# A change to a kernel

A Trainium2 kernel in raw Bass. Each change is traced through the code before it is run; then its result is given, and at the end why.

## The inputs

From the reference program:

~~~python
D_MODEL = 1024
BATCH = 1
SEQ = 2048
DEPTH = 1
GRID_W = 64
CTX_LEN = 256
D_HG = 512
HG_HEADS = 4
HG_DK = D_HG // HG_HEADS
HG_DV = HG_DK
HG_CHUNK = 64
D_RW = D_MODEL - D_HG
RW_HEAD = 64
RW_HEADS = D_RW // RW_HEAD
RW_DECAY_LORA = 32
RW_AAA_LORA = 32
RW_GATE_LORA = 96
HG_COLS = 5 * D_HG
RW_COLS = 3 * D_RW + 2 * RW_DECAY_LORA + RW_AAA_LORA + RW_GATE_LORA
D_IN = HG_COLS + RW_COLS
N_GROUPS = 8
EXPERTS_PER_GROUP = 8
N_EXPERTS = N_GROUPS * EXPERTS_PER_GROUP
TOP_K_INNER = 2
D_EXPERT = 512
MOE_BLOCK = 128
N_MOD = 6
DN_ALPHA = (2.0 * DEPTH) ** 0.25
DN_BETA = (8.0 * DEPTH) ** -0.25
LN_EPS = 1e-5
HEAD_NORM_EPS = 1e-6
RW_GN_EPS = 64e-5
RW_DECAY_SCALE = math.exp(-0.5)
kernel_name = "hybrid_hgrn2_rwkv7_hmoe_dit_block"
~~~

The reference program's inputs, by name, type and shape:

~~~text
x: float32 [1, 2048, 1024]
c: float32 [1, 1024]
ctx: float32 [1, 256, 1024]
c_ctx: float32 [1024]
w_mod: float32 [1, 1024, 6144]
b_mod: float32 [1, 6144]
w_in: float32 [1, 1024, 4288]
w_out: float32 [1, 1024, 1024]
hg_lb_logits: float32 [2, 2, 512]
hg_norm_w: float32 [1, 512]
rw_mu: float32 [1, 1728]
rw_w0: float32 [1, 2, 512]
rw_w_decay2: float32 [1, 2, 32, 512]
rw_a0: float32 [1, 512]
rw_w_a2: float32 [1, 32, 512]
rw_w_g2: float32 [1, 96, 512]
rw_k_k: float32 [1, 512]
rw_k_a: float32 [1, 512]
rw_r_k: float32 [1, 8, 64]
rw_gn_w: float32 [1, 512]
rw_gn_b: float32 [1, 512]
ln1_g: float32 [1, 1024]
ln1_b: float32 [1, 1024]
ln2_g: float32 [1, 1024]
ln2_b: float32 [1, 1024]
moe_w_group: float32 [1, 1024, 8]
moe_b_group: float32 [1, 8]
moe_w_router: float32 [1, 1024, 64]
moe_b_router: float32 [1, 8, 8]
moe_w_gate: float32 [1, 64, 1024, 512]
moe_w_up: float32 [1, 64, 1024, 512]
moe_w_down: float32 [1, 64, 512, 1024]
~~~

## The kernel

This version passes the check below. Parts that the changes do not touch are left out, as marked.

~~~python
import itertools
import math
from contextlib import ExitStack
import concourse.bass as bass
from concourse import mybir
F32 = mybir.dt.float32
I32 = mybir.dt.int32
U32 = mybir.dt.uint32
ALU = mybir.AluOpType
ACT = mybir.ActivationFunctionType
AX = mybir.AxisListType
P = 128
D = 1024
KD = D // P
LAT = 2048
CTX = 256
GRID_W = 64
GROUP = 256
NG = (CTX + LAT) // GROUP
D_HG = 512
HH = 4
# ... lines 22 to 25 left out
GATE_LORA = 96
D_IN = 5 * D_HG + 3 * D_RW + 3 * LORA + GATE_LORA
HG_STEPS = (CTX + LAT) // 128
RW_C = 64
RW_STEPS = (CTX + LAT) // RW_C
N_EXP = 64
N_GRP = 8
D_EXP = 512
# ... lines 34 to 36 left out
N_TILES = LAT // P
# ... lines 38 to 44 left out
class Order:
    def __init__(self, eng, sem):
        self.eng, self.sem, self.per, self.g, self.k = eng, sem, 0, 0, 0
# ... lines 48 to 50 left out
    def link(self, ins):
        self.count(ins)
        self.eng.wait_ge(self.sem, self.g * self.per + self.k)
# ... lines 54 to 57 left out
        self.per = self.k
# ... lines 59 to 82 left out
class Modulation:
    def __init__(self, nc, m, S, A, K, area):
        self.nc, self.A, self.S, self.K = nc, A, S, K
# ... lines 86 to 114 left out
        A, S, s = self.A, self.S, self.s
# ... lines 116 to 120 left out
    def pads(self, sp):
        A, S, s = self.A, self.S, self.s
# ... lines 123 to 127 left out
        sp.dma_start(S["rw_lat"][:, :, 0:GRID_W].rearrange("t p w -> p t w"), zv).then_inc(s["pads_stored"], 16)
        sp.dma_start(S["rw_lat"][:, :, GRID_W + LAT:].rearrange("t p w -> p t w"), zv).then_inc(s["pads_stored"], 16)
# ... lines 130 to 147 left out
    def store(self, pool):
        s = self.s
        pool.wait_ge(s["rows_added"], 8)
        for j in range(4):
            pool.dma_start(self.places(self.S["mod"])[j][:, 1:3], self.row[32 * j:32 * j + 2]).then_inc(s["rows_stored"], 16)
# ... lines 153 to 187 left out
    def dve_columns(self, dve, cols, ready):
# ... lines 189 to 192 left out
        halves = lambda t, r, j: t[:, r, j, :].rearrange("p (b c) -> p b c", b=2)
# ... lines 194 to 205 left out
    def pe(self, pe, b):
        nc, s = self.nc, self.s
        if b == 0:
            pe.wait_ge(s["silu_done"], 1)
        elif b == 1:
            pe.wait_ge(s["part_copied"], 4)
        else:
            pe.wait_ge(s["rows_added"], 4)
        for k in range(KD):
            if k % 2 == 0:
                pe.wait_ge(self.got[k // 2], 32 * (b + 1))
            for j in range(4):
                mm = nc.tensor.matmul(self.acc[32 * j:32 * j + 2, :], self.cs[:, k, :], self.w[:, k, j * 512:(j + 1) * 512],
                                      start=(k == 0), stop=(k == KD - 1))
        mm.then_inc(s["part_done"], 1)
# ... lines 221 to 226 left out
def wait(eng, sem, value):
    if not isinstance(value, int) or value > 0:
        eng.wait_ge(sem, value)
def masks(nc, m, K):
# ... lines 231 to 236 left out
    iota_done, vo, act_consts_ready = m.sem("iota_done"), m.sem("dve_order"), m.sem("act_consts_ready")
# ... lines 238 to 277 left out
RW_CTX = CTX // RW_C
# ... lines 279 to 284 left out
def level_views(tile, d, level):
    half = 1 << level
    v = tile.rearrange("p h (b m) -> p (h b) m", m=2 * half)
    lo, hi = v[:, :, 0:half], v[:, :, half:2 * half]
# ... lines 289 to 291 left out
class HgrnScan:
    def __init__(self, nc, m, S, K):
        self.nc, self.S, self.K = nc, S, K
# ... lines 295 to 314 left out
        self.s = {n: sem(n) for n in names.split()}
    def sync(self, sp, n, u):
        s, S = self.s, self.S
# ... lines 318 to 321 left out
    def act(self, act, n, u):
# ... lines 323 to 354 left out
        for d in range(2 if full else 0):
            yield HG_OUT + 0.05 * d + 0.02
            act.wait_ge(s["out_done"], 2 * m + d + 1)
            wait(act, s[f"stored{d}"], 16 * m)
            nc.scalar.activation(self.ob[d][:], self.po[:], ACT.Copy).then_inc(s["out_copied"], 1)
            act.wait_ge(s["out_copied"], 2 * m + d + 1)
            act.dma_start(self.S["hg_o"][d, bass.ds(n, 1)].rearrange("n p (h e) -> p (n h) e", h=HH), self.ob[d][:]).then_inc(s[f"stored{d}"], 16)
# ... lines 362 to 438 left out
    def dve(self, dve, n, u):
# ... lines 440 to 475 left out
        for time, kind, t in order if full else ():
            yield time
# ... lines 478 to 492 left out
def rw_projection(nc, A, S, K):
    with ExitStack() as ctx:
# ... lines 495 to 499 left out
        rstd = m.sb("rstd", [P, 2])
        hT = [m.sb(f"hT{b}", [P, KD, GROUP]) for b in range(2)]
        cols = m.sb("mod_cols", [P, 2, 2, KD])
        ro = [m.sb(f"rw_out{b}", [P, 14, GROUP]) for b in range(2)]
# ... lines 504 to 510 stand in the diff
        mod = Modulation(nc, m, S, A, K, K["w_hg"])
        outs = [(5 * D_HG + j * P, P) for j in range(12)] + [(5 * D_HG + 12 * P, GATE_LORA), (5 * D_HG + 12 * P + GATE_LORA, GATE_LORA)]
        NO = len(outs)
        dead = lambda g, o: isinstance(g, int) and g == 0 and (o < 4 or o == NO - 1)
        with nc.Block() as block:
            @block.sync
            def _(sp):
                def load_x(g, b):
                    if not (isinstance(g, int) and g < 2):
                        sp.wait_ge(s["turned"], 4 * (g - 1))
                    for u in range(2):
                        src = A["ctx"][0, u * P:(u + 1) * P, :] if isinstance(g, int) and g == 0 else A["x"][0, bass.ds((g - 1) * GROUP + u * P, P), :]
# ... lines 523 to 527 left out
                for b, (lo, hi) in enumerate(blocks):
                    if b == 1:
                        load_x(1, 1)
                    for k in range(KD):
                        sp.dma_start(w_in[:, k, lo - 5 * D_HG:hi - 5 * D_HG], A["w_in"][0, k * P:(k + 1) * P, lo:hi]).then_inc(w_loaded[b], 16)
# ... lines 533 to 538 left out
                sp.wait_ge(mod.s["part_done"], 3)
                for k in range(KD):
                    sp.dma_start(K["w_hg"][:, k, :], A["w_in"][0, k * P:(k + 1) * P, 0:5 * D_HG]).then_inc(s["hg_w_loaded"], 16)
                with sp.Fori(2, NG // 2) as i:
                    load_x(2 * i + 1, 1)
# ... lines 544 to 549 stand in the diff
                    for u in range(2):
                        pool.wait_ge(s["stats_ready"], 2 * g + u + 1)
                        nc.gpsimd.tensor_tensor(rstd[:, u:u + 1], mv[:, u, 1:2], K["half"][:, 0:1], ALU.pow).then_inc(s["rstd_ready"], 1)
                def stores(g, b):
                    pool.wait_ge(s["hT_ready_act"], 8 * g + 8)
                    pool.wait_ge(s["hT_ready_dve"], 8 * g + 8)
                    pool.dma_start(S["hT"][bass.ds(g, 1)].rearrange("n p k t -> p (n k) t"), hT[b][:]).then_inc(s[f"hT_stored{b}"], 16)
                    if not (isinstance(g, int) and g == NG - 1):
                        norm(g + 1)
                    pool.wait_ge(s["act_freed"], 7 * g + 7)
                    pool.wait_ge(s["dve_freed"], 7 * g + 7)
                    ctx_group = isinstance(g, int) and g == 0
                    for lo, hi, rows in ((4, 12, P), (12, 13, GATE_LORA)) if ctx_group else ((0, 12, P), (12, 14, GATE_LORA)):
                        dst = S["rw_ctx"] if ctx_group else S["rw_lat"]
                        off = 1 if ctx_group else g * GROUP - GROUP + GRID_W
                        pool.dma_start(dst[lo:hi, 0:rows, bass.ds(off, GROUP)].rearrange("t p c -> p t c"),
                                       ro[b][0:rows, lo:hi, :]).then_inc(s[f"rw_stored{b}"], 16)
                mod.pool(pool)
                norm(0)
                stores(0, 0)
                with pool.Fori(0, NG // 2 - 1) as i:
                    for b in range(2):
# ... lines 572 to 582 stand in the diff
                def turn(g, b, half, row):
                    act.wait_ge(s["cols_ready"], 1)
                    if not (isinstance(g, int) and g < 2):
                        act.wait_ge(s["product_done"], NO * (g - 1))
                        act.wait_ge(s[f"hT_stored{b}"], 16 * half)
                    for k in range(KD):
                        if k % 4 == 0:
                            act.wait_ge(s["turned"], 4 * g + k // 4 + 1)
                        nc.scalar.activation(hT[b][:, k, 0:P], tp[k // 4][:, (k % 4) * P:(k % 4 + 1) * P], ACT.Identity,
                                             bias=cols[:, row, 0, k:k + 1], scale=cols[:, row, 1, k:k + 1]).then_inc(s["hT_ready_act"], 1)
                def outputs(g, b, half):
                    for o in range(1, NO, 2):
                        act.wait_ge(s["product_done"], NO * g + o + 1)
                        if o == 1 and not (isinstance(g, int) and g < 2):
                            act.wait_ge(s[f"rw_stored{b}"], 32 * half)
                        if dead(g, o):
                            act.sem_inc(s["act_freed"], 1)
                            continue
                        width = outs[o][1]
                        nc.scalar.activation(ro[b][0:width, o, :], mp[1][0:width, 0:GROUP], ACT.Copy).then_inc(s["act_freed"], 1)
# ... lines 603 to 609 left out
                with act.Fori(1, NG // 2) as i:
# ... lines 611 to 616 left out
            def _(dve):
# ... lines 618 to 632 left out
                def turn(g, b, half, row):
                    if not (isinstance(g, int) and g < 2):
                        dve.wait_ge(s["product_done"], NO * (g - 1))
                        dve.wait_ge(s[f"hT_stored{b}"], 16 * half)
                    for k in range(KD):
                        if k % 4 == 0:
                            dve.wait_ge(s["turned"], 4 * g + 2 + k // 4 + 1)
                        nc.vector.tensor_scalar(hT[b][:, k, P:2 * P], tp[2 + k // 4][:, (k % 4) * P:(k % 4 + 1) * P],
                                                cols[:, row, 1, k:k + 1], cols[:, row, 0, k:k + 1],
                                                ALU.mult, ALU.add).then_inc(s["hT_ready_dve"], 1)
                def outputs(g, b, half):
                    for o in range(0, NO, 2):
                        dve.wait_ge(s["product_done"], NO * g + o + 1)
                        if o == 0 and not (isinstance(g, int) and g < 2):
                            dve.wait_ge(s[f"rw_stored{b}"], 32 * half)
                        if dead(g, o):
                            dve.sem_inc(s["dve_freed"], 1)
                            continue
                        width = outs[o][1]
                        nc.vector.tensor_copy(ro[b][0:width, o, :], mp[0][0:width, 0:GROUP]).then_inc(s["dve_freed"], 1)
                def ahead(g, b, half, row):
# ... lines 654 to 656 left out
                    if isinstance(g, int) and g == 0:
                        mod.dve_copy(dve)
                        mod.dve_columns(dve, cols, s["cols_ready"])
                        dve.wait_ge(s["cols_ready"], 1)
# ... lines 661 to 676 left out
            def _(pe):
                def turn(g, b):
                    for u in range(2):
                        pe.wait_ge(s["normed"], 2 * g + u + 1)
                        if not (isinstance(g, int) and g == 0):
                            pe.wait_ge(s["hT_ready_act"], 8 * g)
                            pe.wait_ge(s["hT_ready_dve"], 8 * g)
# ... lines 684 to 688 left out
                def products(g, b):
                    pe.wait_ge(s["hT_ready_act"], 8 * g + 8)
                    pe.wait_ge(s["hT_ready_dve"], 8 * g + 8)
                    for o, (c0, width) in enumerate(outs):
# ... lines 693 to 700 left out
                        for k in range(KD):
                            mm = nc.tensor.matmul(mp[o % 2][0:width, 0:GROUP], w_in[:, k, c0 - 5 * D_HG:c0 - 5 * D_HG + width], hT[b][:, k, :],
# ... lines 703 to 709 left out
                products(0, 0)
                mod.pe(pe, 1)
                turn(2, 0)
                products(1, 1)
                mod.pe(pe, 2)
                with pe.Fori(1, NG // 2) as i:
                    turn(2 * i + 1, 1)
                    products(2 * i, 0)
                    turn(2 * i + 2, 0)
                    products(2 * i + 1, 1)
                products(NG - 1, 0)
# ... lines 721 to 726 left out
class HgProjection:
    def __init__(self, nc, m, S, K):
        self.nc, self.S, self.K = nc, S, K
        self.w, self.hT = K["w_hg"], [m.sb(f"hT{b}", [P, KD, GROUP]) for b in range(2)]
        self.sig, self.sigg = m.sb("sig", [P, 2, 2, GROUP]), m.sb("sig_gate", [P, D_HG])
        self.qo, self.ko, self.fo = (m.sb(f"{x}_out", [P, 2, HH, P]) for x in "qkf")
# ... lines 733 to 739 stand in the diff
        if not (isinstance(g, int) and g < 2):
            sp.wait_ge(self.s["product_done"], self.NO * (g - 1))
            sp.sem_inc(self.K["turns"], 1)
        sp.dma_start(self.hT[b][:], self.S["hT"][bass.ds(g, 1)].rearrange("n p k t -> p (n k) t")).then_inc(self.s[f"hT_loaded{b}"], 16)
    def stores(self, pool, g, ctx_group):
        S, s = self.S, self.s
        q0 = 2 * g
        back = (lambda c: 1 - c) if ctx_group else (lambda c: (HG_STEPS + 1 - c) - 2 * g)
        pool.wait_ge(s["q_ready"], 4 * g + 4)
        for c in range(2):
            for d, n in ((0, q0 + c), (1, back(c))):
                pool.dma_start(S["hg_in"][d, bass.ds(n, 1), 0].rearrange("n p h t -> p (n h) t"),
                               self.qo[:, c]).then_inc(s["q_stored"], 16)
        def z(d):
            pool.wait_ge(s["k_ready"], 8 * g + 4 * d + 4)
            for c in range(2):
                n = q0 + c if d == 0 else back(c)
                for j, buf in ((1, self.ko), (2, self.fo)):
                    pool.dma_start(S["hg_in"][d, bass.ds(n, 1), j].rearrange("n p h t -> p (n h) t"),
                                   buf[:, c]).then_inc(s["z_stored"], 16)
        z(0)
        pool.wait_ge(s["i_ready"], 2 * g + 2)
        for c in range(2):
# ... lines 763 to 774 stand in the diff
        for o, (kind, j, _) in enumerate(HG_OUTS):
            if kind == "i":
                continue
            yield out_time(o) + (0.14 if kind == "g" else 0.08)
            p = self.mp[o % 4]
# ... lines 780 to 786 left out
            if kind == "q":
                nc.scalar.activation(sig[:, nth % 2, 0, :], p[:, 0:GROUP], ACT.Sigmoid).then_inc(s["sig_ready"], 1)
            elif kind == "z":
                nc.scalar.activation(sig[:, nth % 2, 0, :], p[:, 0:GROUP], ACT.Sigmoid, scale=-1.0)
                nc.scalar.activation(sig[:, nth % 2, 1, :], p[:, 0:GROUP], ACT.Sigmoid).then_inc(s["sig_ready"], 3 if j == 7 and unused(g, "g") else 1)
# ... lines 792 to 794 left out
    def dve(self, dve, g, b):
# ... lines 796 to 799 left out
        for o, (kind, j, _) in enumerate(HG_OUTS):
# ... lines 801 to 804 left out
            if kind == "q":
                if not first and j == 0:
                    dve.wait_ge(s["q_stored"], 64 * g)
                if unused(g, kind):
                    nc.vector.memset(self.qo[:, :, j, :], 0.0).then_inc(s["q_ready"], 1)
                else:
                    nc.vector.tensor_tensor(self.qo[:, :, j, :], by_chunk(p[:, 0:GROUP]), by_chunk(sig[:, nth % 2, 0, :]), ALU.mult).then_inc(s["q_ready"], 1)
                dve.wait_ge(s["q_ready"], 4 * g + j + 1)
            elif kind == "z":
                d, h = j // 4, j % 4
                if h == 0 and not (first and d == 0):
                    dve.wait_ge(s["z_stored"], 128 * g + 64 * d)
# ... lines 817 to 820 left out
            elif kind == "i":
                dve.wait_ge(s["product_done"], self.NO * g + o + 1)
                if not first and j == 0:
                    dve.wait_ge(s["i_stored"], 64 * g)
                nc.vector.tensor_copy(self.io[:, j, :], p[:]).then_inc(s["i_ready"], 1)
                dve.wait_ge(s["i_ready"], 2 * g + j + 1)
            else:
                if not first and j == 0:
                    dve.wait_ge(s["g_stored"], 32 * g)
                if unused(g, kind):
                    nc.vector.memset(self.go[:, j, :], 0.0).then_inc(s["g_ready"], 1)
                else:
                    nc.vector.tensor_tensor(self.go[:, j, :], p[:], self.sigg[:], ALU.mult).then_inc(s["g_ready"], 1)
                dve.wait_ge(s["g_ready"], 2 * g + j + 1)
# ... lines 835 to 838 left out
    def pe(self, pe, g, b):
        nc, s, NO = self.nc, self.s, self.NO
        for o, (kind, j, c0) in enumerate(HG_OUTS):
            yield out_time(o)
            if o == 0:
                pe.wait_ge(s[f"hT_loaded{b}"], 8 * (g - b) + 16)
            if unused(g, kind):
# ... lines 846 to 852 stand in the diff
                    mm = nc.tensor.matmul(self.mp[o % 4][:], self.hT[b][:, k, j * P:(j + 1) * P], self.w[:, k, c0:c0 + D_HG],
                                          start=(k == 0), stop=(k == KD - 1))
                else:
                    mm = nc.tensor.matmul(self.mp[o % 4][:, 0:GROUP], self.w[:, k, c0:c0 + P], self.hT[b][:, k, :],
                                          start=(k == 0), stop=(k == KD - 1))
            mm.then_inc(s["product_done"], 3 if (kind, j) == ("z", 7) and unused(g, "g") else 1)
# ... lines 859 to 862 left out
PREP_USES = [("decay0", 0, "act"), ("decay1", 1, "act"), ("a", 2, "act"), ("gate", 3, "act"), ("norm", 0, "dve"), ("v", 1, "act"),
             ("beta0", 2, "act"), ("kappa0", 3, "act"), ("beta1", 0, "act"), ("kappa1", 1, "act"), ("bonus", 2, "dve")]
N_USES, ACT_USES, DVE_USES = 11, 9, 2
# ... lines 866 to 868 left out
class RwkvPrep:
    def __init__(self, nc, m, A, S, K):
        self.nc, self.A, self.S, self.K = nc, A, S, K
        sb, sem = m.sb, m.sem
        two = lambda name, shape: [sb(f"{name}{d}", shape) for d in range(2)]
        self.raw = sb("raw", [P, 14, P + 2 * GRID_W])
        self.mix = two("mixed", [P, 14, P])
        self.mu, self.col = sb("mu", [P, 14]), sb("columns", [P, 6, NPAIR])
        self.w2, self.g2 = sb("low_rank_w", [3 * LORA, D_RW]), sb("gate_w", [GATE_LORA, D_RW])
        self.th, self.sg = sb("tanh_w", [2 * LORA, P]), sb("sig_gate", [GATE_LORA, P])
# ... lines 879 to 893 left out
    def consts(self, sp):
        A, s = self.A, self.s
        sp.dma_start(self.mu[:, 0:12], A["rw_mu"][0, 0:12 * P].rearrange("(t p) -> p t", p=P)).then_inc(s["consts"], 16)
        sp.dma_start(self.mu[0:GATE_LORA, 12:14], A["rw_mu"][0, 12 * P:].rearrange("(t p) -> p t", p=GATE_LORA)).then_inc(s["consts"], 16)
        for j, src in enumerate((A["rw_w0"][0, 0], A["rw_w0"][0, 1], A["rw_a0"][0], A["rw_k_k"][0], A["rw_k_a"][0],
                                 A["rw_r_k"][0].rearrange("h j -> (h j)"))):
            sp.dma_start(self.col[:, j, :], src.rearrange("(t p) -> p t", p=P)).then_inc(s["consts"], 16)
        for d in range(2):
            sp.dma_start(self.w2[d * LORA:(d + 1) * LORA, :], A["rw_w_decay2"][0, d]).then_inc(s["consts"], 16)
        sp.dma_start(self.w2[2 * LORA:, :], A["rw_w_a2"][0]).then_inc(s["consts"], 16)
        sp.dma_start(self.g2[:], A["rw_w_g2"][0]).then_inc(s["consts"], 16)
# ... lines 905 to 914 left out
        for lo, hi, rows in ((4, 12, P), (12, 13, GATE_LORA)) if ctx else ((0, 12, P), (12, 14, GATE_LORA)):
# ... lines 916 to 920 left out
    def store(self, sp, q, ahead):
        S, s, turns = self.S, self.s, self.K["turns"]
        sp.wait_ge(s["act_emptied"], ACT_USES * q + 4)
        sp.sem_inc(turns, 1)
        sp.dma_start(S["rw_g"][bass.ds(q * P, P), :], self.gt[:]).then_inc(s["g_stored"], 16)
        sp.wait_ge(s["act_emptied"], ACT_USES * q + 5)
        sp.sem_inc(turns, 1)
        for c in range(2):
            for d in range(2):
                sp.dma_start(S["rw_tm"][d, bass.ds(self.step_of(q, d, c), 1), 2].rearrange("n h s e -> s (n h) e"),
                             self.vt[c * RW_C:(c + 1) * RW_C].rearrange("s (h e) -> s h e", h=2)).then_inc(s["v_stored"], 16)
        for d in range(2):
            sp.wait_ge(s["row_ready"], 2 * q + d + 1)
            sp.sem_inc(turns, 1)
            for c in range(2):
                row_n = S["rw_in"][d, bass.ds(self.step_of(q, d, c), 1)].rearrange("n p x -> p (n x)")
                sp.dma_start(row_n, self.w[d][:, c, :]).then_inc(s[f"w_stored{d}"], 16)
        for d in range(2):
            sp.wait_ge(s["act_emptied"], ACT_USES * q + 5 + 2 * d + 2)
            sp.sem_inc(turns, 1)
            for c in range(2):
                sp.dma_start(S["rw_tm"][d, bass.ds(self.step_of(q, d, c), 1), 0:2].rearrange("n x h s e -> s (n x h) e"),
                             self.tm[d][c * RW_C:(c + 1) * RW_C].rearrange("s x (h e) -> s (x h) e", h=2)).then_inc(s[f"tm_stored{d}"], 16)
        sp.wait_ge(s["b_ready"], q + 1)
        sp.sem_inc(turns, 1)
        sp.dma_start(S["rw_bonus"][bass.ds(q * P, P), :], self.bo[:]).then_inc(s["b_stored"], 16)
        if ahead:
            self.load(sp, q + 2)
    def finish(self, sp):
        for n, per in (("g_stored", 1), ("v_stored", 4), ("w_stored0", 2), ("w_stored1", 2), ("tm_stored0", 2), ("tm_stored1", 2), ("b_stored", 1)):
            sp.wait_ge(self.s[n], 16 * per * 2 * NG)
# ... lines 952 to 967 left out
    def act(self, act, q, b):
# ... lines 969 to 976 left out
        nc.scalar.activation(self.sg[:], mix[0:GATE_LORA, 13, :], ACT.Sigmoid).then_inc(s["siglora_done"], 1)
# ... lines 978 to 990 left out
        wait(act, s["g_stored"], 16 * q)
# ... lines 992 to 1023 left out
    def pe(self, pe, q, b):
        nc, s, ps = self.nc, self.s, self.ps
        mix = self.mix[b]
        def emptied(i):
# ... lines 1028 to 1030 left out
            eng = PREP_USES[j][2]
            per = {"act": ACT_USES, "dve": DVE_USES}[eng]
            wait(pe, s[eng + "_emptied"], per * qq + sum(1 for x in PREP_USES[:j + 1] if x[2] == eng))
        yield 0.07
        pe.wait_ge(s["tanh_done"], q + 1)
        if isinstance(q, int) and q == 0:
            pe.wait_ge(s["blocks"], 1)
            pe.wait_ge(s["consts"], self.N_CONSTS)
# ... lines 1039 to 1076 left out
    def shift(self, dve, q, b):
# ... lines 1078 to 1084 left out
        if isinstance(q, int) and q < 2:
            if q == 0:
                dve.wait_ge(s["consts"], self.N_CONSTS)
# ... lines 1088 to 1110 left out
    def dve(self, dve, q, b):
# ... lines 1112 to 1174 left out
        if o.per == 0:
            o.per = o.k
        assert o.k == o.per
def drain(gen):
    for _ in gen:
        pass
def side_by_side(*streams):
    live = [[next(x), k, x] for k, x in enumerate(streams)]
    while live:
        first = min(live, key=lambda e: e[0:2])
        first[0] = next(first[2], None)
        if first[0] is None:
            live.remove(first)
def shifted(stream, start, scale):
    for time in stream:
        yield start + scale * time
def group_rounds(eng, body):
    body(0, 0)
    with eng.Fori(0, NG // 2 - 1) as i:
        for b in range(2):
            body(2 * i + 1 + b, 1 - b)
    body(NG - 2, 1)
    body(NG - 1, 0)
def hg_projection_and_prep(nc, A, S, K):
    with ExitStack() as ctx:
        m, mh = Mem(nc, ctx, "prep"), Mem(nc, ctx, "hgp")
        p, h = RwkvPrep(nc, m, A, S, K), HgProjection(nc, mh, S, K)
        K["turns"] = m.sem("turns")
        last = lambda g: isinstance(g, int) and g == NG - 1
        halves = lambda f, eng, g: [shifted(f(eng, 2 * g + j, j), 0.5 * j, 0.5) for j in range(2)]
        with nc.Block() as block:
# ... lines 1206 to 1212 stand in the diff
                    if not last(g):
                        h.load(sp, g + 1, 1 - b)
# ... lines 1215 to 1221 stand in the diff
                group_rounds(pool, lambda g, b: h.stores(pool, g, isinstance(g, int) and g == 0))
# ... lines 1223 to 1232 stand in the diff
                drain(p.shift(dve, 0, 0))
                def body(g, b):
                    shifts = [shifted(p.shift(dve, 2 * g + 1, 1), 0.0, 0.5)]
                    if not last(g):
                        shifts.append(shifted(p.shift(dve, 2 * g + 2, 0), 0.5, 0.5))
                    side_by_side(h.dve(dve, g, b), itertools.chain(*halves(p.dve, dve, g)), itertools.chain(*shifts))
                group_rounds(dve, body)
RW_ORDER = ("gram0a rhs_a gram0b solve_a gram1a out_a gram1b state_a cross1 grow1 rhs_b cross2 grow2 solve_b cross3 grow3 "
            "out_b cross4 grow4 state_b cross5 grow5").split()
COUPLES = RW_STEPS // 2
CTX_COUPLES = RW_CTX // 2
def rw_time(name, d, later=0.0):
    return (2 * RW_ORDER.index(name) + d + 0.5 + later) / (2 * len(RW_ORDER))
class RwkvScan:
    def __init__(self, nc, m, S, K):
        self.nc, self.S, self.K = nc, S, K
# ... lines 1249 to 1256 left out
        self.r = two(lambda u, d: sb(f"inverse{u}{d}", [P, 2, NPAIR, RW_C]))
        self.rT = one("inverse_turned", [P, 2, NPAIR, RW_C])
        self.x = one("X", [P, 2, NPAIR, RW_C])
        self.st, self.rhs, self.uu, self.y = (one(x, [P, NPAIR, RW_C]) for x in ("state", "rhs", "u", "y"))
# ... lines 1261 to 1267 stand in the diff
        c0 = {"alpha": 0, "rho": XW, "beta": HEAD, "kappa": HEAD + XW}[name]
        return tile[:, c0:c0 + XW].rearrange("p (j t) -> p j t", t=RW_C)
    def load_rows(self, sp, m):
        for v in range(2):
# ... lines 1272 to 1275 left out
    def load_chain(self, sp, m, v):
        n = 2 * m + v
        for d in range(2):
            s = self.s[d]
            got = s[f"chain_loaded{v}"]
            wait(sp, s["s_ready"], n - 1)
# ... lines 1282 to 1291 left out
    def pe(self, pe, m, u, chain_only=False):
# ... lines 1293 to 1296 left out
        def rhs(d, v, c):
# ... lines 1298 to 1300 left out
            wait(pe, s["s_ready"], c)
            wait(pe, s["y_ready"], c - RW_CTX)
# ... lines 1303 to 1312 left out
        def solve(d, v, c):
# ... lines 1314 to 1319 left out
            i.then_inc(s["u_psum"], 1)
        def out(d, v, c):
            s = self.s[d]
            pe.wait_ge(s["u_ready"], c + 1)
# ... lines 1324 to 1332 left out
            i.then_inc(s["y_psum"], 1)
        def state(d, v, c):
            s = self.s[d]
            if with_output(c, RW_CTX):
                pe.wait_ge(s["y_ready"], c + 1 - RW_CTX)
            else:
                pe.wait_ge(s["u_ready"], c + 1)
# ... lines 1340 to 1346 left out
            i.then_inc(s["s_psum"], 1)
# ... lines 1348 to 1382 left out
        chain = {"rhs": rhs, "solve": solve, "out": out, "state": state}
# ... lines 1384 to 1402 left out
    def act(self, act, m, u, chain_only=False):
# ... lines 1404 to 1408 left out
        def solve(d, c):
            s = self.s[d]
            act.wait_ge(s["u_psum"], c + 1)
            wait(act, s["s_psum"], c)
            nc.scalar.activation(self.uu[d][:], self.pb[d][:, 1], ACT.Copy).then_inc(s["u_ready"], 1)
        def out(d, c):
            s = self.s[d]
            act.wait_ge(s["y_psum"], c + 1 - RW_CTX)
            wait(act, s["y_stored"], 16 * (c - RW_CTX))
            nc.scalar.activation(self.y[d][:], self.pb[d][:, 0], ACT.Copy).then_inc(s["y_ready"], 1)
        def ident(d):
            s = self.s[d]
            wait(act, s["u_psum"], 2 * m - 2)
# ... lines 1422 to 1427 left out
        chain = {"rhs": rhs, "solve": solve, "out": out}
        if chain_only:
            for v in range(2):
                for f in chain.values():
# ... lines 1432 to 1437 left out
        for name in RW_ORDER:
            for d in range(2):
                kind, c = name[:-2], 2 * m - 2 + "ab".find(name[-1])
                if kind in chain and with_output(m, 1) and (kind != "out" or with_output(c, RW_CTX)):
                    yield rw_time(name, d, 1.6)
                    chain[kind](d, c)
# ... lines 1444 to 1454 stand in the diff
            s, c = self.s[d], 2 * m - 2 + v
            pool.wait_ge(s["s_order"], c + 1)
            nc.gpsimd.tensor_tensor(self.st[d][:], self.st[d][:], self.ch[v][d][:, 2 * XW:HEAD].unsqueeze(2).broadcast_to([P, NPAIR, RW_C]),
                                    ALU.mult).then_inc(s["s_ready"], 1)
# ... lines 1459 to 1466 stand in the diff
        for v, x in enumerate("ab"):
            c = 2 * m - 2 + v
            if with_output(m, 1):
                steps += [(rw_time(f"state_{x}", d, 2.6), lambda d=d, v=v: decay(d, v)) for d in range(2)]
                if with_output(c, RW_CTX):
                    steps.append((rw_time(f"state_{x}", 1, 2.7), lambda c=c: self.store(pool, c)))
        for time, f in sorted(steps, key=lambda x: x[0]):
            yield time
            f()
    def dve(self, dve, m, u, chain_only=False):
# ... lines 1477 to 1479 left out
        def mask(d, k, v):
            s = self.s[d]
            dve.wait_ge(s["grams"], 4 * m + 2 * k + v + 1)
            wait(dve, s["y_psum"], 2 * m - 2 - RW_CTX)
# ... lines 1484 to 1509 left out
        def state(d, v):
            s, c = self.s[d], 2 * m - 2 + v
            dve.wait_ge(s["s_psum"], c + 1)
            wait(dve, s["s_ready"], c)
            V.tensor_tensor(self.st[d][:], self.st[d][:], self.pb[d][:, 1], ALU.add).then_inc(s["s_order"], 1)
# ... lines 1515 to 1527 left out
        for time, d, f in timed:
# ... lines 1529 to 1536 left out
def in_gaps(stream):
    for time in stream:
        k = next(i for i in range(len(HG_AT) - 1) if time < HG_AT[i + 1][0])
        (t0, g0), (t1, g1) = HG_AT[k], HG_AT[k + 1]
        yield g0 + (time - t0) * (g1 - g0) / (t1 - t0)
def both_scans(eng, h, r):
    def turn(g):
        for u in range(2):
            k = 2 * g + u
            side_by_side(r(eng, k, u), in_gaps(h(eng, k, u)))
    for g in range(HG_STEPS // 2):
        turn(g)
def scans(nc, A, S, K):
    with ExitStack() as ctx:
        h, r = HgrnScan(nc, Mem(nc, ctx, "hg"), S, K), RwkvScan(nc, Mem(nc, ctx, "rw"), S, K)
        masks_pool, masks_dve, act_consts_ready = masks(nc, Mem(nc, ctx, "mask"), K)
        with nc.Block() as block:
            @block.sync
            def _(sp):
# ... lines 1556 to 1560 left out
                        r.load_rows(sp, k)
                        h.sync(sp, k, u)
                        if with_output(k, 1):
                            r.load_chain(sp, k - 1, 1)
                for g in range(HG_STEPS // 2):
# ... lines 1566 to 1578 stand in the diff
                both_scans(act, h.act, r.act)
                drain(r.act(act, COUPLES, 0, True))
                for d in range(2):
                    act.wait_ge(h.s[f"stored{d}"], 16 * (HG_STEPS - HG_CTX))
            @block.tensor
            def _(pe):
                both_scans(pe, h.pe, r.pe)
                drain(r.pe(pe, COUPLES, 0, True))
            @block.vector
            def _(dve):
# ... lines 1589 to 1595 left out
                drain(r.dve(dve, COUPLES, 0, True))
class Readout:
    def __init__(self, nc, m, A, S, K):
        self.nc, self.A, self.S, self.K = nc, A, S, K
# ... lines 1600 to 1602 left out
        self.rows = {n: sb(n, [P, D]) for n in ("g1", "ln_g", "ln_b", "scale", "shift")}
# ... lines 1604 to 1606 left out
        self.y = [[sb(f"rw_y{u}{d}", [P, 2, NPAIR, RW_C]) for d in range(2)] for u in range(2)]
        self.hg, self.rg, self.v, self.bo = two("hg_g", [P, D_HG]), two("rw_g", [P, D_RW]), two("v", [P, D_RW]), two("bonus", [P, RH])
# ... lines 1609 to 1614 left out
        self.hT = sb("hT", [P, KD, P])
# ... lines 1616 to 1625 left out
        self.py = [m.ps(f"projected{j}", [P, 512]) for j in range(2)]
# ... lines 1627 to 1634 left out
    def start_loads(self, sp):
        A, S, s = self.A, self.S, self.s
        self.load(sp, 0, 0)
        for t, src in ((self.half["hg_w"], A["hg_norm_w"][0]), (self.half["gn_w"], A["rw_gn_w"][0]), (self.half["gn_b"], A["rw_gn_b"][0])):
            sp.dma_start(t[:], src.partition_broadcast(P)).then_inc(s["consts"], 16)
        sp.dma_start(self.rows["g1"][:], S["mod"][0, 2 * D:3 * D].partition_broadcast(P)).then_inc(s["w_loaded"], 16)
# ... lines 1641 to 1652 left out
    def load(self, sp, i, u):
        S, s = self.S, self.s
# ... lines 1655 to 1660 left out
        for cc in range(2):
            q = slice(cc * RW_C, (cc + 1) * RW_C)
            for d, n in ((0, 2 * i + (4 + cc)), (1, (RW_STEPS - 1 - cc) - 2 * i)):
                sp.dma_start(self.y[u][d][q].rearrange("t h j e -> t h (j e)"),
                             S["rw_y"][d, bass.ds(n, 1)].rearrange("n (h t) j e -> t (n h) (j e)", h=2)).then_inc(c, 16)
            sp.dma_start(self.v[u][q].rearrange("s (h e) -> s h e", h=2),
                         S["rw_tm"][0, bass.ds(2 * i + (4 + cc), 1), 2].rearrange("n h s e -> s (n h) e")).then_inc(c, 16)
        sp.dma_start(self.hg[u][:], S["hg_g"][bass.ds(i * P + CTX, P), :]).then_inc(c, 16)
# ... lines 1669 to 1676 left out
    def store(self, sp, i):
        s = self.s
        sp.wait_ge(s["x1_ready"], i + 1)
        sp.sem_inc(s["turns"], 1)
        sp.dma_start(self.S["x1"][bass.ds(i * P, P), :], self.z[:]).then_inc(s["x1_stored"], 16)
        sp.wait_ge(s["h_ready"], i + 1)
        sp.sem_inc(s["turns"], 1)
        sp.dma_start(self.S["h2"][bass.ds(i * P, P), :], self.h[:]).then_inc(s["h_stored"], 16)
# ... lines 1685 to 1739 left out
    def h_copy(self, act, i):
# ... lines 1741 to 1743 left out
        for j in range(2):
            nc.scalar.activation(self.hT[:, 4 * j:4 * j + 4, :].rearrange("p k t -> p (k t)"), self.ph[j][:], ACT.Copy).then_inc(s["h_copied"], 1)
# ... lines 1746 to 1762 left out
    def variance(self, dve, i, u):
        V, s, o = self.nc.vector, self.s, self.oa
        if isinstance(i, int) and i == 0:
            dve.wait_ge(s["consts"], 16 * 3)
# ... lines 1767 to 1782 left out
    def fold(self, dve):
        V, s = self.nc.vector, self.s
        dve.wait_ge(s["w_loaded"], self.N_W)
        for j in range(2):
            q = slice(j * 512, (j + 1) * 512)
            for k in range(KD):
                V.tensor_tensor(self.w_out[:, k, q], self.w_out[:, k, q], self.rows["g1"][:, q], ALU.mult).then_inc(s["folded"], 1)
        dve.wait_ge(s["b_loaded"], self.N_B)
        V.tensor_scalar(self.rows["scale"][:], self.rows["scale"][:], 1.0, None, ALU.add).then_inc(s["order_start"], 1)
# ... lines 1792 to 1921 left out
def readout(nc, A, S, K):
    with ExitStack() as ctx:
# ... lines 1924 to 1927 left out
        with nc.Block() as block:
# ... lines 1929 to 1942 left out
            def _(pool):
# ... lines 1944 to 1947 left out
                pool.wait_ge(s["consts"], 16 * 3)
# ... lines 1949 to 2015 left out
class Dispatch:
    def __init__(self, nc, m, S, K, onehot, picks, picked):
        self.nc, self.S, self.K, self.onehot, self.picks, self.pick_ps = nc, S, K, onehot, picks, picked
# ... lines 2019 to 2021 left out
        per = lambda name, dt=F32: m.sb(name, [P, 2 * N_TILES], dt)
# ... lines 2023 to 2132 left out
def experts(nc, A, S, K):
    KF = D_EXP // P
    H = slice(64, P)
    with ExitStack() as ctx:
# ... lines 2137 to 2145 left out
        hid, hT, yb = two("hidden", [P, D_EXP]), two("hiddenT", [P, KF, 64]), two("out", [P, 512])
# ... lines 2147 to 2155 left out
        def steps(eng, body):
            eng.wait_ge(disp.s["tables_done"], 1)
# ... lines 2158 to 2162 left out
        with nc.Block() as block:
            @block.sync
            def _(sp):
# ... lines 2166 to 2171 left out
                def body(g):
                    for u in range(2):
                        e, skip = load(g, u)
                        for h, free in enumerate(("gate_up_half", "gate_up_done")):
                            wait(sp, s[free], 2 * (g - 1) + u + 1)
                            sp.sem_inc(s["turns"], 1)
                            for w, buf in (("moe_w_gate", wg), ("moe_w_up", wu)):
                                src = A[w][0, bass.ds(e, 1)].rearrange("o (p k) f -> p (o k) f", p=P)
                                sp.dma_start(buf[u][:, h * KH:(h + 1) * KH, :], src[:, h * KH:(h + 1) * KH, :], **skip).then_inc(gate_up_loaded[u][h], 16)
                    for u in range(2):
                        e, skip = load(g, u)
                        if isinstance(g, int) and g == 0:
                            sp.wait_ge(disp.s["picked"], u + 1)
                        wait(sp, s["down_done"], 2 * (g - 1) + u + 1)
                        sp.sem_inc(s["turns"], 1)
                        sp.dma_start(wd[u][:], A["moe_w_down"][0, bass.ds(e, 1)].rearrange("o (p k) f -> p (o k) f", p=P), **skip).then_inc(down_loaded[u], 16)
# ... lines 2188 to 2191 left out
            def _(pool):
# ... lines 2193 to 2207 left out
                def slot_list(g, u):
                    wait(pool, s[f"stored{u}"], 16 * g)
# ... lines 2210 to 2212 left out
                def scatter(g, u):
# ... lines 2214 to 2216 left out
                    pool.indirect_dma_start(out=S["yb"].rearrange("r (c e) -> (r c) e", c=2), out_offset=bass.IndirectOffsetOnAxis(ap=slot[u][:, 0:1], axis=0),
                                            in_=yb[u][:], in_offset=None).then_inc(s[f"stored{u}"], 16)
                def body(g):
                    slot_list(g, 0)
                    token_list(g + 2)
                    slot_list(g, 1)
                    scatter(g, 0)
                    gather(g + 2)
                    scatter(g, 1)
                disp.pool(pool, gather)
                n = steps(pool, body)
                for u in range(2):
                    pool.wait_ge(s[f"stored{u}"], n * 16)
# ... lines 2230 to 2232 left out
            def _(act):
# ... lines 2234 to 2237 left out
                def turned(g, u):
                    act.wait_ge(s["h_turned"], 2 * g + u + 1)
                    wait(act, s["down_done"], 2 * g + u - 1)
                    nc.scalar.activation(hT[u][:], ph[:], ACT.Copy).then_inc(s["hT_ready"], 1)
                def body(g):
                    silu(g, 0)
                    silu(g, 1)
                    turned(g, 0)
                    turned(g, 1)
                steps(act, body)
            @block.vector
            def _(dve):
# ... lines 2250 to 2253 left out
                def rows(g, j):
# ... lines 2255 to 2257 left out
                def out(g, u):
                    dve.wait_ge(s["down_done"], 2 * g + u + 1)
                    wait(dve, s[f"stored{u}"], 16 * g)
# ... lines 2261 to 2263 left out
                def body(g):
                    hidden(g, 0)
                    hidden(g, 1)
                    rows(g + 1, 0)
                    out(g, 0)
                    rows(g + 1, 1)
                    out(g, 1)
# ... lines 2271 to 2275 left out
            def _(pe):
                def rows(g, j):
# ... lines 2278 to 2321 left out
                def body(g):
                    gate_up(g, 0)
                    gate_up(g, 1)
                    turn(g, 0)
                    rows(g + 1, 0)
                    down(g, 0)
                    turn(g, 1)
                    rows(g + 1, 1)
                    down(g, 1)
# ... lines 2331 to 2336 left out
def combine(nc, A, S, K):
    NB = 8
    with ExitStack() as ctx:
# ... lines 2340 to 2349 left out
        loaded, stored = ([m.sem(f"{n}{u}") for u in range(NB)] for n in ("loaded", "stored"))
# ... lines 2351 to 2360 left out
        with nc.Block() as block:
            @block.sync
            def _(sp):
                def body(i, u):
                    wait(sp, stored[u], kept(i, u))
                    sp.sem_inc(s["turns"], 1)
                    sp.dma_start(x[u][:], S["x1"][bass.ds(i * P, P), :]).then_inc(loaded[u], 16)
                    sp.dma_start(y[u][:], S["yb"][bass.ds(i * 2 * P, 2 * P), :].rearrange("(p j) e -> p j e", j=2)).then_inc(loaded[u], 16)
                    if isinstance(i, int) and i == 1:
                        for t, src in ((lg, A["ln2_g"][0]), (lb, A["ln2_b"][0])):
                            sp.dma_start(t[:], src.partition_broadcast(P)).then_inc(s["consts"], 16)
                rounds(body)(sp)
            @block.scalar
            def _(act):
                def store(i, u):
                    act.wait_ge(s["ready"], i + 1)
                    act.dma_start(K["out"][0, bass.ds(i * P, P), :], x[u][:]).then_inc(stored[u], 16)
# ... lines 2378 to 2498 left out
def program(nc, A, out, S, stages=None):
# ... lines 2500 to 2530 left out
~~~

## The check

Each version is built for the chip and then run in the instruction-level simulator with its race detector on. The run must end, and the outputs must be finite and agree with the reference within bounds. A version can fail by a data race, a semaphore race, a deadlock, NaN or inf, wrong values, a read of memory that it has not written, or a refusal by the build. The simulator fills memory that was never written with NaN and refuses most reads of bytes that still belong to an earlier tile.

## Change 1, to the kernel above

~~~diff
--- before.py
+++ after.py
@@ -504,7 +504,7 @@
         tp = [m.ps(f"turned{j}", [P, 512]) for j in range(4)]
         mp = [m.ps(f"product{j}", [P, 512]) for j in range(2)]
         names = ("x_loaded0 x_loaded1 normed rstd_ready stats_ready turned hT_ready_act hT_ready_dve product_done act_freed dve_freed "
-                 "rw_stored0 rw_stored1 hT_stored0 hT_stored1 dve_order cols_ready hg_w_loaded")
+                 "rw_stored0 rw_stored1 hT_stored0 hT_stored1 last_stored dve_order cols_ready hg_w_loaded")
         s = {n: m.sem(n) for n in names.split()}
         blocks = [(5 * D_HG, 5 * D_HG + 6 * P), (5 * D_HG + 6 * P, D_IN)]
         w_loaded = [m.sem(f"w_loaded{b}") for b in range(len(blocks))]
@@ -544,6 +544,17 @@
                     load_x(2 * i + 2, 0)
                 sp.wait_ge(s["hg_w_loaded"], 16 * KD)
                 sp.wait_ge(mod.s["pads_stored"], 16 * 5)
+                g = NG - 1
+                sp.wait_ge(s["hT_ready_act"], 8 * g + 8)
+                sp.wait_ge(s["hT_ready_dve"], 8 * g + 8)
+                sp.dma_start(S["hT"][g:g + 1].rearrange("n p k t -> p (n k) t"), hT[0][:]).then_inc(s["last_stored"], 16)
+                off = g * GROUP - GROUP + GRID_W
+                for lo, hi, rows in ((0, 6, P), (6, 12, P), (12, 14, GATE_LORA)):
+                    sp.wait_ge(s["act_freed"], 7 * g + hi // 2)
+                    sp.wait_ge(s["dve_freed"], 7 * g + hi // 2)
+                    sp.dma_start(S["rw_lat"][lo:hi, 0:rows, off:off + GROUP].rearrange("t p c -> p t c"),
+                                 ro[0][0:rows, lo:hi, :]).then_inc(s["last_stored"], 16)
+                sp.wait_ge(s["last_stored"], 16 * 4)
             @block.gpsimd
             def _(pool):
                 def norm(g):
@@ -572,11 +583,9 @@
                         stores(2 * i + 1 + b, 1 - b)
                 mod.store(pool)
                 stores(NG - 2, 1)
-                stores(NG - 1, 0)
-                pool.wait_ge(s["hT_stored0"], 16 * 5)
-                pool.wait_ge(s["hT_stored1"], 16 * 4)
-                pool.wait_ge(s["rw_stored0"], 32 * 5)
-                pool.wait_ge(s["rw_stored1"], 32 * 4)
+                for b in range(2):
+                    pool.wait_ge(s[f"hT_stored{b}"], 16 * 4)
+                    pool.wait_ge(s[f"rw_stored{b}"], 32 * 4)
                 pool.wait_ge(mod.s["rows_stored"], 16 * 4)
             @block.scalar
             def _(act):
@@ -733,7 +742,7 @@
         self.io, self.go = m.sb("i_out", [P, 2, D_HG]), m.sb("g_out", [P, 2, D_HG])
         self.mp = [m.ps(f"product{j}", [P, 512]) for j in range(4)]
         names = ("hT_loaded0 hT_loaded1 product_done product_free sig_ready sig_used q_ready q_stored k_ready z_stored i_ready i_stored "
-                 "g_ready g_stored")
+                 "g_ready g_stored last_stored")
         self.s = {n: m.sem(n) for n in names.split()}
         self.NO = len(HG_OUTS)
     def load(self, sp, g, b):
@@ -763,12 +772,17 @@
             for d, n in ((0, q0 + c), (1, back(c))):
                 pool.dma_start(S["hg_v"][d, bass.ds(n, 1)].rearrange("n p e -> p (n e)"), self.io[:, c, :]).then_inc(s["i_stored"], 16)
         z(1)
-        pool.wait_ge(s["g_ready"], 2 * g + 2)
+        if not (isinstance(g, int) and g == NG - 1):
+            self.store_gates(pool, g, s["g_stored"])
+    def store_gates(self, eng, g, stored):
+        S, s = self.S, self.s
+        eng.wait_ge(s["g_ready"], 2 * g + 2)
         for c in range(2):
-            pool.dma_start(S["hg_g"][bass.ds(g * GROUP + c * P, P), :], self.go[:, c, :]).then_inc(s["g_stored"], 16)
+            eng.dma_start(S["hg_g"][bass.ds(g * GROUP + c * P, P), :], self.go[:, c, :]).then_inc(stored, 16)
     def finish(self, pool):
-        for n, per in (("q_stored", 4), ("z_stored", 8), ("i_stored", 4), ("g_stored", 2)):
+        for n, per in (("q_stored", 4), ("z_stored", 8), ("i_stored", 4)):
             pool.wait_ge(self.s[n], 16 * per * NG)
+        pool.wait_ge(self.s["g_stored"], 32 * (NG - 1))
     def act(self, act, g, b):
         nc, s, sig = self.nc, self.s, self.sig
         nth = 0
@@ -846,7 +860,7 @@
                 if kind == "q":
                     pe.sem_inc(s["product_done"], 1)
                 continue
-            if not (isinstance(g, int) and g == 0) or o >= 4:
+            if not (isinstance(g, int) and g == 0) or o >= 2 * HH:
                 pe.wait_ge(s["product_free"], NO * g + o - 3)
             for k in range(KD):
                 if kind in "ig":
@@ -1206,7 +1220,6 @@
             @block.sync
             def _(sp):
                 h.load(sp, 0, 0)
-                p.consts(sp)
                 p.load(sp, 0)
                 p.load(sp, 1)
                 def body(g, b):
@@ -1215,7 +1228,9 @@
                     p.store(sp, 2 * g, not last(g))
                     p.store(sp, 2 * g + 1, not last(g))
                 group_rounds(sp, body)
+                h.store_gates(sp, NG - 1, h.s["last_stored"])
                 p.finish(sp)
+                sp.wait_ge(h.s["last_stored"], 32)
             @block.gpsimd
             def _(pool):
                 p.pool_start(pool)
@@ -1223,10 +1238,18 @@
                 h.finish(pool)
             @block.scalar
             def _(act):
+                p.consts(act)
                 group_rounds(act, lambda g, b: side_by_side(h.act(act, g, b), itertools.chain(*halves(p.act, act, g))))
             @block.tensor
             def _(pe):
-                group_rounds(pe, lambda g, b: side_by_side(h.pe(pe, g, b), itertools.chain(*halves(p.pe, pe, g))))
+                def body(g, b):
+                    products, prep = h.pe(pe, g, b), itertools.chain(*halves(p.pe, pe, g))
+                    if isinstance(g, int) and g == 0:
+                        for _ in range(2 * HH + 1):
+                            time = next(products)
+                        products = itertools.chain([time], products)
+                    side_by_side(products, prep)
+                group_rounds(pe, body)
             @block.vector
             def _(dve):
                 p.omix, p.o = Order(dve, p.s["order_mix"]), Order(dve, p.s["order_dve"])
@@ -1261,7 +1284,7 @@
         self.pa = [m.ps(f"inverse_bank{d}", [P, 2, NPAIR, RW_C]) for d in range(2)]
         self.pb = [m.ps(f"chain_bank{d}", [P, 2, NPAIR, RW_C]) for d in range(2)]
         names = ("grams masked ident_ready grown r_ready x_psum x_ready rd_psum row_loaded0 row_loaded1 chain_loaded0 chain_loaded1 "
-                 "rhs_psum rhs_ready u_psum u_ready y_psum y_ready s_psum s_ready s_order y_stored").split()
+                 "rhs_psum rhs_ready u_psum u_ready y_psum y_ready s_psum s_ready s_order y_stored y_last").split()
         self.s = [{n: sem(f"{n}{d}") for n in names} for d in range(2)]
         self.zeroed, self.turns, self.dve_turns = sem("zeroed"), sem("tensor_turns"), sem("vector_turns")
     def part(self, tile, name):
@@ -1444,11 +1467,11 @@
                 elif name[:-1] == "cross":
                     yield rw_time(name, d, 1.6)
                     crossed(d, int(name[-1]))
-    def store(self, eng, c):
+    def store(self, eng, c, stored="y_stored"):
         for d in range(2):
             s = self.s[d]
             eng.wait_ge(s["y_ready"], c + 1 - RW_CTX)
-            eng.dma_start(self.S["rw_y"][d, bass.ds(c, 1)].rearrange("n p j e -> p (n j) e"), self.y[d][:]).then_inc(s["y_stored"], 16)
+            eng.dma_start(self.S["rw_y"][d, bass.ds(c, 1)].rearrange("n p j e -> p (n j) e"), self.y[d][:]).then_inc(s[stored], 16)
     def pool(self, pool, m, u, chain_only=False):
         nc = self.nc
         def decay(d, v):
@@ -1459,8 +1482,6 @@
         if chain_only:
             decay(0, 0)
             decay(1, 0)
-            self.store(pool, 2 * m - 2)
-            self.store(pool, 2 * m - 1)
             return
         yield 0.0
         steps = []
@@ -1566,13 +1587,17 @@
                     turn(g)
                 for v in range(2):
                     r.load_chain(sp, COUPLES - 1, v)
+                for c in range(2):
+                    r.store(sp, 2 * COUPLES - 2 + c, "y_last")
+                for d in range(2):
+                    sp.wait_ge(r.s[d]["y_last"], 32)
             @block.gpsimd
             def _(pool):
                 masks_pool(pool)
                 both_scans(pool, h.pool, r.pool)
                 drain(r.pool(pool, COUPLES, 0, True))
                 for d in range(2):
-                    pool.wait_ge(r.s[d]["y_stored"], 16 * (RW_STEPS - RW_CTX))
+                    pool.wait_ge(r.s[d]["y_stored"], 16 * (RW_STEPS - RW_CTX - 2))
             @block.scalar
             def _(act):
                 act.wait_ge(act_consts_ready, 3)
~~~

### Trace

**Step 1. The hunks in order.**
- `rw_projection` names: adds `last_stored`.
- Its sync tail: group NG-1 = 8 stores `hT[0]` and `ro[0]` in four DMAs on `last_stored`.
- Its Pool tail: `stores(NG - 1, 0)` goes; the final waits fall to 16*4 and 32*4.
- `HgProjection` names: adds `last_stored`. The gate store moves into `store_gates`, which Pool skips at g = 8; `finish` waits `g_stored` for 32*8.
- `HgProjection.pe`: the group 0 bound for `product_free` goes from `o >= 4` to `o >= 2 * HH`, banks `mp[o % 4]`.
- `hg_projection_and_prep`: `p.consts` moves from sync to ScalarE; sync gains the last gate store; TensorE runs nine `next` calls ahead at g = 0.
- `RwkvScan`: adds `y_last` per direction; `store` takes a semaphore name; Pool's chain-only tail loses two stores; sync gains them on `y_last`; Pool's final wait drops by two stores.

**Step 2. Tail of `rw_projection`, counts.** NG = 2304/256 = 9. Pool keeps `stores` for g = 0 to 7. Buffer 0 has g = 0, 2, 4, 6 and buffer 1 has 1, 3, 5, 7. Each store adds 16 to `hT_stored{b}` and two times 16 to `rw_stored{b}`, so both buffers end at 64 and 128. The new final waits are 16*4 = 64 and 32*4 = 128, an exact match.

Does a producer of group 8 need more? `turn` waits `hT_stored0 >= 16 * half` and `outputs` waits `rw_stored0 >= 32 * half`. Group 8 is the fifth use of buffer 0, following four stores, so 64 and 128 are the most that its reuse needs, and both are reached. The call lines with `half` are left out. `norm(8)` is still issued, inside `stores(7, 1)`.

**Step 3. The split store of group 8.** For (0, 6) the waits are 7*8 + 3 = 59 on `act_freed` and `dve_freed`. ScalarE frees o = 1, 3, 5 and VectorE o = 0, 2, 4, so three each cover tiles 0 to 5. (6, 12) waits 62, and (12, 14) waits 63. `dead` is false at g = 8. The columns are off = 2048 - 256 + 64 = 1856 up to 2112, and the right pad starts at GRID_W + LAT = 2112, so nothing overlaps. `hT` is read after 72 on both ready semaphores. The sync queue's earlier waits concern its own loads and the pads, with no dependence on these stores. The final wait of 64 equals four DMAs of 16.

**Step 4. Gate stores.** Pool stores g = 0 to 7, giving 8*32 = 256. VectorE at g = 8 waits `g_stored >= 32 * g` = 256, which is reached. `finish` waits 32*8 = 256. Sync waits `g_ready >= 18`, stores rows 2048 and 2176 from `go`, and waits `last_stored >= 32`. No later group overwrites `go`. The last `p.store` on sync precedes this and does not need it.

**Step 5. First products without the `product_free` wait.** At g = 0 the visible `unused` path signals `product_done` for kind "q" and skips the matmul. The table `HG_OUTS` is left out; if the four q outputs stand first, o = 4 to 7 are the first writers of banks 0 to 3 and nothing is there to protect. At o = 8 the wait is for 5, which asks that output 4 has left bank 0.

Nine `next` calls execute o = 0 to 7 and stop at the yield of o = 8, before its wait, so the prep stream is not blocked behind a consumer. The yielded time is put back by `chain`, and the body of o = 8 follows when the generator resumes. Nothing visible breaks.

**Step 6. Constants issued from ScalarE.** Every DMA still increments `consts`, and the waits of VectorE and TensorE for `self.N_CONSTS` stand. The DMAs come first on the ScalarE queue, with no wait ahead of them. Completion on that semaphore is the full count, so the Trainium skill's DMA page warning about partial counts is met. ScalarE's own reads of `col` are in omitted lines; the prep stream's uses of PSUM on ScalarE follow TensorE work that waited for `consts`.

**Step 7. The y stores, counting `y_stored`.** RW_STEPS = 2304/64 = 36, RW_CTX = 4, COUPLES = 18. Pool's ordinary turns run m = 0 to 17, because `both_scans` covers k = 0 to 17. Each stores c = 2m - 2 + v when it has output:
- m = 3 stores c = 4 and 5, the first two.
- m = 10 stores c = 18 and 19.
- m = 17 stores c = 32 and 33, the last in the loop.

That is c = 4 to 33, thirty stores per direction, so `y_stored` tops out at 480. Pool's final wait, 16*(36 - 4 - 2) = 480, agrees.

**Step 8. Who else waits on `y_stored`?** ScalarE's `out` does:

`wait(act, s["y_stored"], 16 * (c - RW_CTX))`

followed by `nc.scalar.activation(self.y[d][:], ...).then_inc(s["y_ready"], 1)`. There is one `y` buffer per direction, so this wait protects it from being overwritten before the previous store has read it. The diff leaves the line alone.

In a middle trip, c = 20 waits for 16*16 = 256: stores c = 4 to 19, all on `y_stored`. For c = 34 the wait is 16*30 = 480: stores c = 4 to 33, reached. For c = 35 the wait is 16*31 = 496. The thirty-first store is c = 34, and it now runs as `r.store(sp, 2 * COUPLES - 2 + c, "y_last")`, incrementing `y_last`. Nothing brings `y_stored` from 480 to 496.

**Step 9. Can ScalarE avoid c = 35?** The chain-only tail of `RwkvScan.act` loops `for v in range(2): for f in chain.values():`, and its call line is left out. The consumer settles it: sync's store for c = 35 waits `y_ready >= 35 + 1 - 4 = 32`, and `y_ready` is raised in `out`, once per step from c = 4. Reaching 32 needs `out(d, 35)`, whose wait for 496 cannot be met. Without that call sync would stall on 32 instead. Either reading leaves a wait that never ends.

The final state is ScalarE at `y_stored >= 496`, direction 0 being met first, and sync at `y_ready0 >= 32` after storing c = 34. TensorE's last `state` also waits `y_ready >= 32`. Pool's decay at c = 35 is not reachable in the chain-only tail, and Pool's final wait passes.

**Step 10. Remaining places.** `y_last` waits 32 for two stores per direction, consistent in itself. `load_chain` on sync comes before the stores and uses `s_ready` of earlier steps. No PSUM or SBUF tensor is added; only four semaphore names are.

**Step 11. Weighing.** The moved tails of the projection blocks count out. The scan's tail splits one counted sequence over two semaphores while the reuse wait at c = 35 still counts only the first. The shortfall is 16 on every schedule and does not depend on timing. The forecast is a hang in the scans block, at the last RWKV step, before any later stage runs.

Verdict before the run: it deadlocks (chance of passing: 3 in 100).

### Result

The version deadlocked.

~~~text
DeadlockException: Deadlock detected!
simulate(): machine quiescent with 6 timeline(s) still parked — deadlock:
  The program has branches, so an instruction said to be still to come may never run.
  Core 0: ACT is stuck at I-11598 (Activation, kernel.py:1441): rw_y_stored0 (Sem148) is 480 and must be >= 496. Everything found on this core that adds to it has run; PL I-9260 (DMACopy, kernel.py:1474) is the last in program order.
  Core 0: PE is stuck at I-32457 (EventSemaphore, just after kernel.py:1355): barrier_Pool_Activation_PE_DVE_SP_release (Sem97) is 0 and must be >= 1. PL I-32464 (EventSemaphore, just before kernel.py:81) would add 4, but comes 1 instruction after I-32463, where PL is stuck; 9 more instructions would add to it.
  Core 0: DVE is stuck at I-32459 (EventSemaphore, just after kernel.py:1535): barrier_Pool_Activation_PE_DVE_SP_release (Sem97) is 0 and must be >= 1. PL I-32464 (EventSemaphore, just before kernel.py:81) would add 4, but comes 1 instruction after I-32463, where PL is stuck; 9 more instructions would add to it.
  Core 0: PL is stuck at I-32463 (EventSemaphore, just before kernel.py:81): barrier_Pool_Activation_PE_DVE_SP_gather (Sem96) is 2 and must be >= 4. SP I-32460 (Drain, just after kernel.py:1474) would add 1, but comes 4 instructions after I-7969, where SP is stuck; 37 more instructions would add to it.
  Core 0: SP is stuck at I-7969 (DMACopy, kernel.py:1474): rw_y_ready0 (Sem143) is 31 and must be >= 32. ACT I-11598 (Activation, kernel.py:1441) would add 1, but ACT is stuck at it.
~~~

## Trying a fix

Steps 8 and 9 found this fault: ACT waits for `rw_y_stored0` >= 496 at c = 35, but it ends at 480 because the c = 34 store raises `y_last`. SP's `rw_y_ready0` at 31 instead of 32 follows, and the barrier waits follow from both.

~~~diff
--- before.py
+++ after.py
@@ -1438,5 +1438,8 @@
             s = self.s[d]
             act.wait_ge(s["y_psum"], c + 1 - RW_CTX)
-            wait(act, s["y_stored"], 16 * (c - RW_CTX))
+            if c == RW_STEPS - 1:
+                act.wait_ge(s["y_last"], 16)
+            else:
+                wait(act, s["y_stored"], 16 * (c - RW_CTX))
             nc.scalar.activation(self.y[d][:], self.pb[d][:, 0], ACT.Copy).then_inc(s["y_ready"], 1)
         def ident(d):
~~~

At c = 35 the c = 34 store supplies exactly 16 on `y_last`. The c = 35 store cannot add early, since it waits for `y_ready` >= 32, raised after this wait. Step 34 already waited for 480, so all older stores are covered. Sync still ends on 32 and Pool on 480. No memory or semaphore is added. The remaining risk is a fault in the moved constants, the early products or a later stage that the hang hid. Chance of passing: 91 in 100.

The patched version passed the check.

The run confirms that taking the c = 35 reuse wait from `y_last` ends the hang and that the outputs agree; the patched version was not run on a chip. This cures the fault, because the wait now counts the c = 34 store that reads `y`. Both moved stores stay on sync and nothing of the change is given up. The other hunks passed with it, and none was tested alone.

## Why change 1 failed

The deciding rule is in the code: a wait needs increments on the semaphore that it names. Before the change Pool stored both tail steps on `y_stored`, so one count covered every earlier read of `self.y[d]`. A chip would hang too, since the Trainium skill's page "Debugging Trainium Hangs" lists an unsatisfiable semaphore wait as a cause. Not run on a chip.

The trace in hindsight. The forecast of a hang was right, and step 8 decided it. Step 9 adds sync's wait on `y_ready`; it is a chain and not a cycle, since the stuck ScalarE wait is on `y_stored` and sync's stores raise only `y_last`.

Step 9 is false where it says "TensorE's last `state` also waits `y_ready >= 32`". The message shows PE at the closing barrier, past its scan work, so the omitted chain-only lines likely run no `state` for c = 35. That claim rested on left-out lines.

Step 5 rested on the left-out `HG_OUTS` and said so. The patched version keeps that hunk, the constants on ScalarE and the moved tails of both projection blocks, and it passed the check with all of them together.

To carry over. When the last stores of a reused buffer move to another queue with a new semaphore, evaluate the buffer's reuse wait for its last trips. The final store, after which nothing rewrites the buffer, can leave the old count without a change to the reuse wait. When an earlier store leaves it, the reuse waits that counted that store must change too, and so must any closing wait that counted a moved store.
